# A change to a kernel

A Trainium2 kernel in raw Bass. Each change is traced through the code before it is run; then its result is given, and at the end why.

## The inputs

From the reference program:

~~~python
D_MODEL = 1024
BATCH = 1
SEQ = 256
DEPTH = 1
RET_HEADS = 4
RET_DK = 128
RET_DV = 256
RET_CHUNK = 128
ROPE_BASE = 10000.0
MOBA_HEADS = 8
MOBA_DH = 64
MOBA_BLOCK = 256
MOBA_TOPK = 3
MOBA_QBLOCK = 64
FFN_HIDDEN = ((8 * D_MODEL + 3 * 256 - 1) // (3 * 256)) * 256
RET_QK = RET_HEADS * RET_DK
RET_V = RET_HEADS * RET_DV
MOBA_W = MOBA_HEADS * MOBA_DH
IN_SPLITS = (RET_QK, RET_QK, RET_V, RET_V, MOBA_W, MOBA_W, MOBA_W, D_MODEL, D_MODEL)
IN_COLS = sum(IN_SPLITS)
RMS_EPS = 1e-6
GN_EPS = 1e-5
NEG = -1e30
DEPTH_2 = 2
N_A = DEPTH_2 // 2
N_B = DEPTH_2 - N_A
PLE_DIM = 256
FOX_HEADS = 16
FOX_HEAD_DIM = D_MODEL // FOX_HEADS
FOX_IN = 3 * D_MODEL + FOX_HEADS
FOX_GATE_BIAS = 3.0
MLA_HEADS = 16
QK_NOPE_DIM = 128
QK_ROPE_DIM = 64
V_HEAD_DIM = 128
Q_LORA_RANK = 384
KV_LORA_RANK = 256
ROPE_THETA = 10000.0
D_FF = 2816
BLOCK_Q = 128
LN_EPS = 1e-5
ALPHA = (2 * DEPTH_2) ** 0.25
BETA = (8 * DEPTH_2) ** -0.25
_drawn_inputs = setup_inputs
def setup_inputs(seed=0):
    out = dict(first_inputs(seed))
    for name, value in second_inputs(seed + 1).items():
        if name != "x":
            out[name + "_2"] = value
    return out
def setup_inputs(seed=0):
    import zlib
    import numpy as np
    out = dict(_drawn_inputs(seed))
    spreads = {}
    factors = {'norm1_w': 3.536,
     'q_norm_w': 8.0,
     'k_norm_w': 8.0,
     'norm2_w': 4.273,
     'ple_b_gate_2': 8.0,
     'fox_b_f_2': 44.36,
     'mla_q_norm_2': 8.0,
     'kv_norm_2': 8.0}
    for name, (base, spread) in spreads.items():
        noise = np.random.default_rng([zlib.crc32(name.encode()), seed]).standard_normal(out[name].shape)
        drawn = base * np.exp(spread * noise) if base else spread * noise
        out[name] = __import__('jax').numpy.asarray(drawn.astype(out[name].dtype))
    for name, factor in factors.items():
        out[name] = (out[name] * factor).astype(out[name].dtype)
    return out
~~~

## The kernel

This version passes the check below. Parts that the changes do not touch are left out, as marked.

~~~python
from contextlib import ExitStack
import math
import numpy as np
import concourse.bass as bass
from concourse import mybir
P = 128
T = 2
S = T * P
D = 1024
KD = D // P
CH = 512
RING = 3
HRING = 4
UNIT = 2048
# ... lines 15 to 18 left out
MOBA_H, MOBA_DH = 8, 64
FOX_H, FOX_DH = 16, 64
MLA_H, NOPE, ROPE_D, VD = 16, 128, 64, 128
QL, KVL = 384, 256
PLE = 256
RMS_EPS, LN_EPS, GN_EPS = 1e-6, 1e-5, 1e-5
ALPHA = float((2 * 2) ** 0.25)
# ... lines 26 to 53 left out
    for name, half in (("rope_ret", RET_DK // 2), ("rope_mla", ROPE_D // 2)):
# ... lines 55 to 60 left out
def weight_units(w):
# ... lines 62 to 65 left out
    def dense(stage, m, k0, kts, c0, n):
        rows = m[k0 * P:(k0 + kts) * P, c0:c0 + n].rearrange("(k p) n -> p k n", p=P)
# ... lines 68 to 73 left out
    def chunks(stage, m, k, c0, count, n=CH, per=4, first=0):
# ... lines 75 to 91 left out
    def fox_qk(j):
# ... lines 93 to 131 left out
def build(nc, dram, marks):
# ... lines 133 to 135 left out
    slots, before = [], []
# ... lines 137 to 156 left out
    with ExitStack() as ctx:
        def sb(name, cols, dt=F32):
            return ctx.enter_context(nc.sbuf_tensor(name, [P, cols], dt))
# ... lines 160 to 164 left out
        all_hi, all_lo = sb("w_hi", HRING * UNIT, F32R), sb("w_lo", HRING * UNIT, F32R)
        w_hi, w_lo = ([m[:, s * UNIT:(s + 1) * UNIT] for s in range(HRING)] for m in (all_hi, all_lo))
        x = sb("x", T * D)[:, :].rearrange("p (t n) -> p t n", t=T)
# ... lines 168 to 177 stand in the diff
        tanh = sb("tanh", T * CH)[:, :].rearrange("p (t n) -> p t n", t=T)
        gb = sb("gb", 2 * D)[:, :].rearrange("p (a n) -> p a n", a=2)
        ident = sb("ident", P)[:, :]
# ... lines 181 to 198 left out
        psum_e = sb("exp_sum", 8)[:, :]
        rsum = sb("exp_rsum", 4)[:, :]
# ... lines 201 to 209 left out
            def tiles(self, a, n):
                return self(a * n).rearrange("p (a n) -> p a n", a=a)
        common = Carve()
        pr = common.tiles(2, 384)
        pT = common.tiles(2, 384)
# ... lines 215 to 223 left out
        rv = c1.tiles(T, D)
        mqk = c1.tiles(4, 512)
# ... lines 226 to 232 stand in the diff
        sga = c1b.tiles(T, D)
        sgb = c1b.tiles(T, D)
        normed = c1b.tiles(T, D)
# ... lines 236 to 238 left out
        xt_gain = xt[:, :, S:S + 1]
        XT_PART = [(0, 2), (2, 4), (4, 8)]
# ... lines 241 to 254 stand in the diff
        qT = cm(2 * 4 * S).rearrange("p (b k n) -> p b k n", b=2, k=4)
        cp = carve()
        pp = cp.tiles(T, D)
        pz = cp.tiles(T, CH)
        pb = cp(D)
        low = ctx.enter_context(nc.psum_tensor("bank", [P, 4, CH], F32))[:, :, :]
        bank = [low[:, b] for b in range(4)]
        acc_t = ctx.enter_context(nc.psum_tensor("acc", [P, T, D], F32))
        acc = acc_t[:, :, :]
# ... lines 264 to 272 left out
        pe_done, act_done, dve_done = sem("pe_done"), sem("act_done"), sem("dve_done")
# ... lines 274 to 286 left out
        counts = {"pe_done": 0, "act_done": 0, "dve_done": 0}
# ... lines 288 to 294 left out
        def note(label, name, value):
            assert label not in found, label
            found[label] = (name, value)
        def need(eng, *label):
            if not marks:
                return
            name, value = marks[label]
            if seen.get((eng, name), 0) < value:
                seen[(eng, name)] = value
                ENG[eng].wait_ge(sems[name], value)
# ... lines 305 to 319 left out
        def _(sp):
# ... lines 321 to 337 left out
            def load_ffn(f):
                u0 = unit_at[f"ffn{f}"][0]
                gate, up, down = ffn_w[f]
                def columns(m, u_slot, need_lo, i):
# ... lines 342 to 344 left out
                    src = m.rearrange("(k p) n -> p k n", p=P)
# ... lines 346 to 368 left out
            while u < N_UNITS:
# ... lines 370 to 375 left out
                if u == 6:
                    for name, dst in CONSTS:
                        sp.dma_start(dst, const_src[name]).then_inc(const_loaded, 16)
# ... lines 379 to 386 left out
        def _(pool):
# ... lines 388 to 395 left out
            for u, unit in enumerate(units):
                if u == unit_at["ffn1"][0] + 2:
# ... lines 398 to 404 left out
                    for n, (rows, value) in enumerate(((fkz[64:66, 0], 1.0), (fkz[0:2, 1], 1.0), (fqz[64:P, 0], -1.0),
                                                       (fqz[0:64, 1], -1.0))):
                        pool.memset(rows, value * FOX_DH ** 0.5).then_inc(zeros_set, 1)
                        pool.wait_ge(zeros_set, 6 + n)
                if u in pool_units:
                    cols, s = unit[1] * unit[2] or UNIT, slots[u]
                    pool.wait_ge(w_hi_done, u + 1)
                    pool.tensor_tensor(w_lo[s][:, 0:cols], w_raw[u % RING][:, 0:cols], w_hi[s][:, 0:cols].bitcast(F32),
                                       ALU.subtract).then_inc(w_lo_done[u % RING], 1)
# ... lines 414 to 430 stand in the diff
            freed = {b: None for b in range(8)}
            def take(b, label):
                if freed[b]:
                    need("pe", *freed[b])
                freed[b] = label
            def transposes(b, free, label, pairs):
                take(b, free)
                for c, src in pairs:
                    mm = pe.matmul(bank[b][:, c:c + P], src, ident, is_transpose=True, start=True, stop=True)
                mm.then_inc(pe_done, mark("pe_done", *label))
# ... lines 441 to 518 left out
            def chunk(stage, banks, src=None, slot0=0, half=None, ready=None):
                c = Chunk(stage, banks, src, slot0, half, ready)
                c.run(*range(len(c.us)))
# ... lines 522 to 527 left out
            def unit_steps(stage, banks, **kw):
                c = Chunk(stage, banks, **kw)
                return [(lambda w=w: c.run(w)) for w in range(len(c.us))]
            def to_xT(site, src, qs_=(0, 1), b0=0, between=None, tiles=range(T)):
                for t in tiles:
                    if t and between:
                        between()
                    for q in qs_:
                        need("pe", *site_ready(site, t, q))
                        transposes(turn_bank(site, t, q, b0 + t * len(qs_) + q - qs_[0]), ("xT", site, t, q), ("T", site, t, q),
                                   [(j * P, src[:, t, (4 * q + j) * P:(4 * q + j + 1) * P]) for j in range(4)])
            def need_xT(site, qs_=(0, 1)):
                for t in range(T):
                    for q in qs_:
                        need("pe", "xT", site, t, q)
            def ffn(f, site, src=None, mid=None, kv_down=None, ahead=None):
# ... lines 544 to 688 left out
                for t in range(T):
                    down(u, u // RING + 1, hTh, hTl, False, False, (t,))
                    if t == 0:
# ... lines 692 to 700 stand in the diff
                        out = b[:, c0:c0 + (t + 1) * P]
                        terms = qk(h, t)
                        for j, (a, b_) in enumerate(terms):
# ... lines 704 to 723 stand in the diff
                        weigh(s - 2)
                    for work in fill.get(s, ()):
                        work()
# ... lines 727 to 734 left out
            def entry():
# ... lines 736 to 739 left out
                for u in range(2):
                    wh, wl = (m[slots[u]][:, :].rearrange("p (k n) -> p k n", k=4) for m in (w_hi, w_lo))
                    for half in range(2):
                        ks = range(4 * u + 2 * half, 4 * u + 2 * half + 2)
                        end = u == 1 and half == 1
                        hi, lo = ((w_hi_done, w_lo_done[u]) if half else (half_hi, half_lo))
                        for ts in ((0,), (1,)) if end else ((0, 1),):
                            pe.wait_ge(hi, 1 if half and not u else u + 1)
# ... lines 748 to 755 left out
                            pe.wait_ge(lo, 1 if half else u + 1)
# ... lines 757 to 801 left out
            ga0, ga1, gb1 = (unit_steps(f"{n}{c}", ((2, 3), (0, 1))[c]) for n, c in (("ga", 0), ("ga", 1), ("gb", 1)))
# ... lines 803 to 805 left out
                for t in range(T):
                    need("pe", "qkT", "mnorm", i, t)
# ... lines 808 to 825 stand in the diff
            moba_out1.run(0, tiles=(1,))
            w_o0.run(0, tiles=(0,))
            to_xT("mix", sga, (1,), b0=6)
# ... lines 829 to 836 left out
            ffn(0, 1, normed, ahead=lambda: to_xT("raw", x, (0,), b0=4, tiles=(0,)))
# ... lines 838 to 854 left out
            for l in range(2):
                def turn_ckv():
                    for t in range(T):
                        need("pe", "ckv", t)
                        take(6 + t, ("ckvT", t))
                        for c in range(3):
                            src = cq[:, t, c * P:(c + 1) * P] if c < 2 else kr[:, t, :]
# ... lines 862 to 902 left out
                if l == 0:
# ... lines 904 to 939 left out
                    def fox_qk(h, t):
                        need("pe", "fT", f"fox_q{h // 4}")
                        need("pe", "fT", f"fox_k{h // 4}")
# ... lines 943 to 963 stand in the diff
                    o1.run(1, tiles=(1,), part=0)
                    to_xT(3, x, (0,), b0=4, tiles=(0,))
                    o1.run(1, tiles=(1,), part=1)
                else:
# ... lines 968 to 980 left out
                    def uq(g, ms=(2, 0, 1)):
                        u = unit_at["uq"][g]
                        pe.wait_ge(w_lo_done[u % RING], u // RING + 1)
                        wh, wl = (w[slots[u]][:, 0:3 * QL].rearrange("p (k m n) -> p k m n", k=3, m=3)
                                  for w in (w_hi, w_lo))
# ... lines 986 to 995 stand in the diff
                                mm.then_inc(pe_done, mark("pe_done", "qrf", g))
# ... lines 997 to 1007 stand in the diff
                        need("pe", "qr", g)
                        return [(qT[:, g % 2, h % 2, tok(t)], kT[:, h, keys]),
# ... lines 1010 to 1012 left out
                    for c in range(4):
                        for i in range(2):
# ... lines 1015 to 1040 stand in the diff
                    ob1.run(1, tiles=(1,), part=0)
                    to_xT(7, x, (0,), b0=4, tiles=(0,))
# ... lines 1043 to 1072 left out
        def _(act):
# ... lines 1074 to 1077 left out
            def split_to(n):
                while split[0] < min(n, N_UNITS):
                    u = split[0]
                    cols = units[u][1] * units[u][2] or UNIT
                    act.wait_ge(w_loaded[u % RING], 32 * (u // RING + 1) - elsewhere(u))
                    if before[u] >= 0:
                        act.wait_ge(w_used, before[u] + 1)
                    raw, hi = w_raw[u % RING][:, 0:cols], w_hi[slots[u]][:, 0:cols]
                    if units[u][0] == "fox_f":
                        raw, hi, _, both = gate_weights(u)
                        nc.scalar.activation(both, w_raw[u % RING][:, 0:KD * 64].rearrange("p (k n) -> p k n", k=KD),
                                             ACT.Copy, scale=0.0).then_inc(act_done, mark("act_done"))
                        act.wait_ge(act_done, counts["act_done"])
                    nc.scalar.activation(hi, raw, ACT.Copy).then_inc(w_hi_done, 1)
                    split[0] += 1
# ... lines 1093 to 1095 left out
            def go(label, out, in_, func=ACT.Copy, **kw):
                nc.scalar.activation(out, in_, func, **kw).then_inc(act_done, mark("act_done", *label))
            def xT_evac(site, qs_=(0, 1), slot0=0, b0=0, scale=1.0, tiles=range(T)):
                for t in tiles:
                    for q in qs_:
                        need("act", "T", site, t, q)
                        b = turn_bank(site, t, q, b0 + t * len(qs_) + q - qs_[0])
                        go(("xTh", site, t, q), xTh[:, slot0 + 4 * q:slot0 + 4 * q + 4, t * P:(t + 1) * P],
                           bank[b].rearrange("p (k n) -> p k n", k=4), scale=scale)
            def load_norm(site):
# ... lines 1106 to 1108 left out
                act.dma_start(gb[:, 0, :], bcast_rows(g, D)).then_inc(gb_loaded, 16)
                if b is not None:
                    act.dma_start(gb[:, 1, :], bcast_rows(b, D)).then_inc(gb_loaded, 16)
# ... lines 1112 to 1145 left out
            def load_p(l):
                if l:
                    need("act", "pT", l - 1)
                act.dma_start(pin, dram["pT"][l].rearrange("(k p) n -> p k n", p=P)).then_inc(p_loaded, 16)
            def ffn(f, mid=None):
# ... lines 1151 to 1168 left out
                def hT_round(i, used, dst):
# ... lines 1170 to 1172 left out
                    nc.scalar.activation(dst, hid, ACT.Copy).then_inc(hT_hi, 1)
# ... lines 1174 to 1193 left out
                nc.scalar.activation(hTh, bank[5].rearrange("p (k n) -> p k n", k=2), ACT.Copy).then_inc(hT_hi, 1)
# ... lines 1195 to 1202 left out
            def attention(name, heads, fill):
                def exps(h):
                    need("act", "soft", name, h)
# ... lines 1206 to 1216 stand in the diff
                    if s < heads:
# ... lines 1218 to 1223 stand in the diff
                    go(label if a else (), kz[rows, a, j, cols], src[rows])
            def copy_chunk(stage, banks, dst, kw=lambda t: {}):
# ... lines 1226 to 1272 left out
            for n, stage in enumerate(("mq0", "mk0")):
                ahead(stage)
                for t in range(T):
                    need("act", "full", stage, t)
                    go(("ev", stage, t), mqk[:, 2 * n + t], bank[2 * n + t], **whole_root(t))
                    act.wait_ge(act_done, counts["act_done"])
# ... lines 1279 to 1299 left out
            for i in range(2):
                for t in range(T):
                    need("act", "qkTf", "mnorm", i, t)
                    src = bank[4 + 2 * i + t].rearrange("p (k n) -> p k n", k=4)
# ... lines 1304 to 1308 left out
            def keep_gate(n, c):
                stage, dst = f"{n}{c}", {"ga": sga, "gb": sgb}[n]
# ... lines 1311 to 1316 left out
            attention("moba", MOBA_H,
                      {0: [lambda: keep_gate("ga", 0)], 1: [lambda: split_to(unit_at["ga1"][0] + RING)],
                       2: [lambda: keep_gate("ga", 1)], 3: [lambda: split_to(unit_at["gb0"][0] + RING)],
                       4: [lambda: xT_evac("ret", (0,), slot0=8)], 5: [lambda: keep_gate("gb", 0)],
# ... lines 1321 to 1327 stand in the diff
            xT_evac("mix", (1,), slot0=8, b0=6, scale=0.5)
            split_to(unit_at["ffn0"][0] + 1)
# ... lines 1330 to 1335 left out
            for l in range(2):
# ... lines 1337 to 1370 left out
                if l == 0:
# ... lines 1372 to 1378 left out
                    act.wait_ge(act_done, counts["act_done"])
# ... lines 1380 to 1383 left out
                    def keep_turned(stage, b):
# ... lines 1385 to 1387 left out
                        src = bank[b].rearrange("p (k n) -> p k n", k=2)
# ... lines 1389 to 1391 left out
                    for a in range(2):
                        for dst in (fkz[64 - 64 * a:65 - 64 * a, a], fqz[65 - 64 * a:66 - 64 * a, a]):
                            act.dma_start(dst, fg[a::2, 1]).then_inc(gates_placed, 16)
# ... lines 1395 to 1400 left out
                    u5, uo = unit_at["fox_v5"][0], unit_at["fox_o0"][0]
                    fill = {}
# ... lines 1403 to 1412 stand in the diff
                    act.dma_start(norm_c[:, 0:QL], bcast_rows(dram["q_norm"], QL)).then_inc(aux_loaded, 16)
                    ahead("dq0")
# ... lines 1415 to 1425 left out
                    def keep_q(g):
                        need("act", "qnf", g)
# ... lines 1428 to 1451 stand in the diff
                root_table()
                norm_and_turn(3 + 4 * l, early=unit_at[f"ffn{2 + 2 * l}"][0] + 2, b0=4)
# ... lines 1454 to 1456 left out
                act.dma_start(pb, bcast_rows(dram["ple_b"][l], D)).then_inc(aux_loaded, 16)
                if l == 0:
                    load_p(1)
                def keep_ple_p(c):
# ... lines 1461 to 1464 left out
                    act.wait_ge(act_done, counts["act_done"])
# ... lines 1466 to 1501 left out
                act.wait_ge(act_done, counts["act_done"])
# ... lines 1503 to 1505 left out
                if l:
                    act.wait_ge(act_done, counts["act_done"])
# ... lines 1508 to 1511 left out
                act.wait_ge(act_done, counts["act_done"])
# ... lines 1513 to 1517 left out
                act.wait_ge(act_done, counts["act_done"])
# ... lines 1519 to 1526 left out
                act.wait_ge(act_done, counts["act_done"])
# ... lines 1528 to 1537 left out
        def _(dve):
            ENG["dve"] = dve
            split = [0]
            def split_to(n):
                while split[0] < min(n, N_UNITS):
                    u = split[0]
                    if u not in pool_units:
                        dve.wait_ge(w_hi_done, u + 1)
                        if units[u][0] == "fox_f":
                            raw, hi, low_part, _ = gate_weights(u)
                            nc.vector.tensor_tensor(low_part, raw, hi.bitcast(F32), ALU.subtract)\
                                .then_inc(w_lo_done[u % RING], 1)
                        else:
                            lo(u, units[u][1] * units[u][2] or UNIT)
                    split[0] += 1
            def lo(u, cols=UNIT):
# ... lines 1554 to 1559 left out
            def did(ins, *label):
                ins.then_inc(dve_done, mark("dve_done", *label))
            def settle():
                dve.wait_ge(dve_done, counts["dve_done"])
# ... lines 1564 to 1578 left out
            def xT_evac(site, qs_=(0, 1), slot0=0, b0=0, scale=None, tiles=range(T)):
                for t in tiles:
                    for q in qs_:
                        need("dve", "xTh", site, t, q)
                        b = turn_bank(site, t, q, b0 + t * len(qs_) + q - qs_[0])
                        sl = (slice(None), slice(slot0 + 4 * q, slot0 + 4 * q + 4), slice(t * P, (t + 1) * P))
                        src = bank[b].rearrange("p (k n) -> p k n", k=4)
                        if scale is None:
                            did(nc.vector.tensor_tensor(xTl[sl], src, xTh[sl].bitcast(F32), ALU.subtract),
                                "xT", site, t, q)
                        else:
                            did(nc.vector.scalar_tensor_tensor(out=xTl[sl], in0=src, scalar=scale,
                                                               in1=xTh[sl].bitcast(F32), op0=ALU.mult,
                                                               op1=ALU.subtract), "xT", site, t, q)
# ... lines 1593 to 1597 left out
            def norm_and_turn(site, finish, rms=False, b0=0, late=None, centred=None, scaled=None, late_too=None):
# ... lines 1599 to 1624 left out
                def part(t, q):
# ... lines 1626 to 1669 left out
            def ffn(f, alpha, mid=None):
                u0 = unit_at[f"ffn{f}"][0]
                g0 = f * FI
                half = 0.5 if f == 0 else 0.25
                sums0 = f * (FI - 1)
                ups0 = f * (FI - 2)
                def add_crosses(done, b, dst, copied, summed):
                    dve.wait_ge(copied, done)
                    nc.vector.tensor_tensor(halves(dst), low[:, b:b + 2, 0:S], halves(dst), ALU.add).then_inc(summed, 1)
                def hidden(i, gate):
                    dve.wait_ge(tanh_done, i + (g0 + 1))
                    nc.vector.scalar_tensor_tensor(out=hid, in0=halves(tanh[:, 0]), scalar=1.0, in1=gate,
                                                   op0=ALU.add, op1=ALU.mult).then_inc(hid_part, 1)
                def hidden_up(i, up):
                    dve.wait_ge(hid_part, i + (g0 + 1))
                    nc.vector.scalar_tensor_tensor(out=hid, in0=hid, scalar=half, in1=up,
                                                   op0=ALU.mult, op1=ALU.mult).then_inc(hid_done, 1)
                def halves(a):
                    return a.rearrange("p (k n) -> p k n", k=2)
                def hT_rest(i, hh, hl):
                    dve.wait_ge(hT_hi, i + (g0 + 1))
                    nc.vector.tensor_tensor(hl, hid, hh.bitcast(F32), ALU.subtract).then_inc(hT_lo, 1)
# ... lines 1692 to 1721 left out
                nc.vector.tensor_tensor(hTl, halves(bank[5]), hTh.bitcast(F32), ALU.subtract).then_inc(hT_lo, 1)
# ... lines 1723 to 1728 left out
                def finish(t):
                    for n in range(2):
# ... lines 1731 to 1737 stand in the diff
                        need("dve", "exp", name, h - 4)
                    s, b = 2 * (h % 4), bank[4 + h % 2]
                    if h == 0:
                        dve.wait_ge(zeros_set, 1)
                    if h >= 2:
                        need("dve", "PT", name, h - 2)
                    for t in range(T):
                        c = slice(0, P) if t == 0 else slice(P, 3 * P)
# ... lines 1746 to 1767 stand in the diff
                    need("dve", "xTh", 0, k)
                    did(nc.vector.scalar_tensor_tensor(out=xTl[:, k, :], in0=xt[:, k, 0:S], scalar=xt_gain[:, k],
# ... lines 1770 to 1774 left out
            def half_unit(u, n):
# ... lines 1776 to 1781 left out
                nc.vector.tensor_tensor(w_lo[slots[u]][:, cols], w_raw[u][:, cols], w_hi[slots[u]][:, cols].bitcast(F32),
                                        ALU.subtract).then_inc(w_lo_done[u] if n else half_lo, 1)
# ... lines 1784 to 1876 left out
            def gated(n, t):
# ... lines 1878 to 1901 left out
            split_to(unit_at["ga0"][0] + RING)
            fill = {s: [lambda u=u: split_to(u + RING)] for s, u in
# ... lines 1904 to 1913 stand in the diff
                    need("dve", "full", f"ret_out{n}", t)
                    m = sga[:, t, n * CH:(n + 1) * CH]
# ... lines 1916 to 1930 left out
            def update(stage, alpha, banks=(0, 1)):
                for t in range(T):
# ... lines 1933 to 1943 stand in the diff
                did(nc.vector.tensor_tensor(cTl[:, 0:2, :], pin,
                                            cTh[:, 0:2, :].bitcast(F32), ALU.subtract), "pT", l)
            def add_chunk(stage, n, t, banks, alpha):
                need("dve", "full", f"{stage}{n}", t)
                add(t, n, alpha, bank[banks[t]], "ev", f"{stage}{n}", t)
            ahead("w_o0")
            norm_and_turn(1, update("w_o", 1.0), rms=True, b0=4)
            finish = ffn(0, 1.0)
            for t in range(T):
                finish(t)
            for l in range(2):
# ... lines 1955 to 1993 left out
                if l == 0:
# ... lines 1995 to 2003 left out
                    need("dve", "fln")
                    did(nc.vector.tensor_tensor_scan(fg[:, 1], fg[:, 0], fg[:, 3], 0.0, ALU.add, ALU.subtract), "cumf")
# ... lines 2006 to 2020 stand in the diff
                    for t in range(T):
                        need("dve", "cqstd", t)
# ... lines 2023 to 2035 left out
                    def turn_rope(g):
                        need("dve", "qrf", g)
                        if g >= 2:
                            need("dve", "S", "mla", 2 * g - 3)
                        for h in range(2):
# ... lines 2041 to 2070 stand in the diff
                norm_and_turn(site, add_ffn, late=lambda: split_to(u0 + 4))
                split_to(u0 + 5)
# ... lines 2073 to 2148 left out
~~~

## The check

Each version is built for the chip and then run in the instruction-level simulator with its race detector on. The run must end, and the outputs must be finite and agree with the reference within bounds. A version can fail by a data race, a semaphore race, a deadlock, NaN or inf, wrong values, a read of memory that it has not written, or a refusal by the build. The simulator fills memory that was never written with NaN and refuses most reads of bytes that still belong to an earlier tile.

## Change 1, to the kernel above

~~~diff
--- before.py
+++ after.py
@@ -168,10 +168,9 @@
         xT = sb("xT", 16 * 2 * S, F32R)[:, :].rearrange("p (k a n) -> p k a n", k=16, a=2)
         xTh, xTl = xT[:, :, 0], xT[:, :, 1]
         cqTh, cqTl = xTh[:, 13:16], xTl[:, 13:16]
-        cTh = sb("cTh", 3 * S, F32R)[:, :].rearrange("p (k n) -> p k n", k=3)
-        cTl = sb("cTl", 3 * S, F32R)[:, :].rearrange("p (k n) -> p k n", k=3)
-        hTh = sb("hTh", 2 * S, F32R)[:, :].rearrange("p (k n) -> p k n", k=2)
-        hTl = sb("hTl", 2 * S, F32R)[:, :].rearrange("p (k n) -> p k n", k=2)
+        sTh = sb("sTh", 5 * S, F32R)[:, :].rearrange("p (k n) -> p k n", k=5)
+        sTl = sb("sTl", 5 * S, F32R)[:, :].rearrange("p (k n) -> p k n", k=5)
+        cTh, cTl, hTh, hTl = sTh[:, 0:3], sTl[:, 0:3], sTh[:, 3:5], sTl[:, 3:5]
         hLh, hLl = xTh[:, 8:10], xTl[:, 8:10]
         hid = sb("hid", 2 * S)[:, :].rearrange("p (k n) -> p k n", k=2)
         norm_c = hid.rearrange("p k n -> p (k n)")[:, 0:QL]
@@ -226,7 +225,6 @@
         mqT = c1.tiles(4, S)
         mv = c1.tiles(T, 512)
         mkz = c1(2 * 4 * S).rearrange("p (a k n) -> p a k n", a=2, k=4)
-        mo = mqk.rearrange("p (b t) n -> p b t n", b=2)[:, 0]
         rtmp = arena[:, 0:512]
         c1b = carve()
         ro = c1b.tiles(T, D)
@@ -241,14 +239,11 @@
         cf = carve()
         fv = cf.tiles(T, D)
         fg = decay.rearrange("p h n -> p (h n)")[0:FOX_H, 0:4 * S].rearrange("p (a n) -> p a n", a=4)
-        fo = cf.tiles(T, D)
         fkz, fqz = (cf(2 * 8 * S).rearrange("p (a k n) -> p a k n", a=2, k=8) for _ in "kq")
         cm = carve()
         kT = cm.tiles(MLA_H, S)
         vv = cm.tiles(T, MLA_H * VD)
-        cq_ = cm(2 * 512)
-        cq = cq_[:, 0:T * QL].rearrange("p (t n) -> p t n", t=T)
-        mlo = cq_.rearrange("p (b t n) -> p b t n", b=2, t=T)
+        cq = cm.tiles(T, QL)
         kr = arena[:, 0:T * 2 * ROPE_D].rearrange("p (t n) -> p t n", t=T)
         rope_q = cm.tiles(2, S)
         krT = cm(S)
@@ -414,17 +409,26 @@
         def gb_count(site):
             return 16 if site < 2 else 32 * site - 16
         def site_ready(site, t, q):
-            return {"ret": ("gated", q, t), "moba": ("o", "moba", MOBA_H - 1), "mix": ("ev", f"moba_out{q}", t),
-                    "fox": ("o", "fox", 8 * q + 7), "raw": ("ffn_out", 0, t)}.get(site, ("norm", site, t, q))
-        TURN_BANK = {4: (4, 5, 6, 7), 8: (4, 5, 6, 7), 5: (6, 7, 0, 1)}
+            return {"ret": ("gated", q, t), "mix": ("ev", f"moba_out{q}", t),
+                    "raw": ("ffn_out", 0, t)}.get(site, ("norm", site, t, q))
+        def head_place(name, h):
+            if name == "mla":
+                return slice(0, P), h
+            return slice(64 * (h % 2), 64 * (h % 2) + 64), h // 2 + (8 if name == "fox" else 0)
+        def out_bank(name, h):
+            return 7 if name == "moba" or h % 2 == 0 else 3
+        TURN_BANK = {3: (4, 0, 6, 7), 4: (4, 5, 6, 7), 7: (4, 7, 6, 5), 8: (4, 5, 6, 7), 5: (6, 7, 0, 1)}
         def turn_bank(site, t, q, b):
             return TURN_BANK[site][2 * t + q] if site in TURN_BANK else b
         LAST_BANK = [3, 2]
-        O_BANK = [2, 3, 2, 3, 2, 1, 0, 1]
         def q_bank(g):
             return 0 if g else 4
-        FOX_FILL = {0: [("fox_q2", 2, 1)], 1: [("fox_k2", 3, 0)], 2: [("fox_k2", 3, 1)], 7: [("fox_q3", 2, 0)],
-                    8: [("fox_q3", 2, 1)], 9: [("fox_k3", 3, 0)], 10: [("fox_k3", 3, 1)]}
+        def rope_bank(g):
+            return (2 - g % 2) if g else 5
+        OA_BANK, OB_BANK = ((2, 1), (0, 4)), ((5, 1), (2, 0))
+        FOX_FILL = {0: [("fox_q2", 2, 1)], 1: [("fox_k2", 2, 0)], 2: [("fox_k2", 2, 1)], 7: [("fox_q3", 2, 0)],
+                    8: [("fox_q3", 2, 1)], 9: [("fox_k3", 2, 0)], 10: [("fox_k3", 2, 1)]}
+        FOX_BANK = (2, 5)
         @block.tensor
         def _(pe):
             ENG["pe"] = pe
@@ -692,9 +696,9 @@
                         pe.wait_ge(hT_lo, g0 + FI)
                     down(u + 1, (u + 1) // RING + 1, hLh, hLl, False, True, (t,), ahead if t else None)
                 note(("ffn_full", f, 1, 1), "w_used", u + 2)
-            def attention(name, heads, qk, v, dv, fill):
+            def attention(name, heads, qk, v, fill, lead):
                 def scores(h):
-                    take(4 + h % 2, ("soft", name, h))
+                    take(4 + h % 2, ("weights", name, h))
                     b = bank[4 + h % 2]
                     for t in range(T):
                         c0 = t * P
@@ -704,20 +708,22 @@
                             mm = pe.matmul(out, a, b_, start=j == 0, stop=j == len(terms) - 1)
                     mm.then_inc(pe_done, mark("pe_done", "S", name, h))
                 def turn(h):
-                    need("pe", "exp", name, h)
+                    need("pe", "weights", name, h)
                     transposes(6, ("pT", name, h), ("PT", name, h),
                                [(c * P, pr[:, h % 2, c * P:(c + 1) * P]) for c in range(3)])
                 def weigh(h):
-                    take(7, ("o", name, h))
+                    take(out_bank(name, h), ("o", name, h))
                     need("pe", "pT", name, h)
-                    b, p = bank[7], pT[:, h % 2]
-                    pe.matmul(b[:, 0:dv], p[:, 0:P], v(h, 0), start=True, stop=True)
-                    pe.matmul(b[:, dv:2 * dv], p[:, P:2 * P], v(h, 0), start=True, stop=False)
-                    pe.matmul(b[:, dv:2 * dv], p[:, 2 * P:3 * P], v(h, 1), start=False, stop=True)\
+                    out, p = bank[out_bank(name, h)][:, 0:S], pT[:, h % 2]
+                    pe.matmul(out, v(h, 0), p[:, 0:S], start=True, stop=False)
+                    pe.matmul(out[:, P:S], v(h, 1), p[:, S:S + P], start=False, stop=True)\
                         .then_inc(pe_done, mark("pe_done", "PV", name, h))
                 for s in range(heads + 2):
                     if s < heads:
                         scores(s)
+                    else:
+                        for work in lead.get(s, ()):
+                            work()
                     if 1 <= s <= heads:
                         turn(s - 1)
                     if s >= 2:
@@ -808,18 +814,17 @@
             need("pe", "ev", "mv0", 1)
             pe.wait_ge(zeros_set, 3)
             attention("moba", MOBA_H, lambda h, t: [(mqT[:, h // 2, tok(t)], mkz[:, h % 2, h // 2, 0:(t + 1) * P])],
-                      lambda h, t: mv[:, t, h * MOBA_DH:(h + 1) * MOBA_DH], MOBA_DH,
+                      lambda h, t: mv[:, t, h // 2 * P:(h // 2 + 1) * P],
                       {0: [ga0[1]], 1: [ga1[0]], 2: [ga1[1]], 3: [lambda: gb0.run(0)],
                        4: [lambda: gb0.run(1, tiles=(0,)), lambda: to_xT("ret", ro, (0,))],
                        5: [lambda: gb0.run(1, tiles=(1,))],
-                       6: [lambda: to_xT("ret", ro, (1,), b0=2)], 7: [gb1[0]], 8: [gb1[1]]})
+                       6: [lambda: to_xT("ret", ro, (1,), b0=2)], 7: [gb1[0]]}, {8: [gb1[1]]})
             need_xT("ret")
             chunk("ret_out0", (2, 3), slot0=8)
-            to_xT("moba", mo, (0,), b0=4)
             chunk("ret_out1", (0, 1), slot0=8)
-            need_xT("moba", (0,))
-            chunk("moba_out0", (0, 1))
-            moba_out1 = Chunk("moba_out1", (2, 3))
+            need("pe", "o", "moba", MOBA_H - 1)
+            chunk("moba_out0", (0, 1), src=(sTh, sTl))
+            moba_out1 = Chunk("moba_out1", (2, 3), src=(sTh, sTl))
             w_o0 = Chunk("w_o0", (0, 1), slot0=8, ready="mix")
             moba_out1.run(0, tiles=(0,))
             to_xT("mix", sga, (0,), b0=4)
@@ -943,21 +948,17 @@
                         return [(fqz[:, h % 2, h // 2, tok(t)], fkz[:, h % 2, h // 2, 0:(t + 1) * P])]
                     def fox_v(h, t):
                         need("pe", "ev", f"fox_v{4 + h // 8}", 1)
-                        return fv[:, t, h * FOX_DH:(h + 1) * FOX_DH]
+                        return fv[:, t, h // 2 * P:(h // 2 + 1) * P]
                     v5 = Chunk("fox_v5", (0, 1))
-                    o0, o1 = (Chunk(f"fox_o{c}", b, ready="fox") for c, b in ((0, (0, 1)), (1, (2, 3))))
+                    o0, o1 = (Chunk(f"fox_o{c}", b, slot0=8, ready="fox") for c, b in ((0, (0, 1)), (1, FOX_BANK)))
                     fill = {s: [lambda n=n, b=b, m=m: turned(n, b, (m,)) for n, b, m in a] for s, a in FOX_FILL.items()}
                     for n in range(4):
                         fill[3 + n] = [lambda n=n: v5.run(n // 2, tiles=(n % 2,))]
-                    fill |= {11: [lambda: to_xT("fox", fo, (0,), tiles=(0,))], 12: [lambda: o0.run(0, tiles=(0,), part=0)],
-                             13: [lambda: to_xT("fox", fo, (0,), tiles=(1,)), lambda: o0.run(0, tiles=(0,), part=1)], 14: [lambda: o0.run(0, tiles=(1,))],
-                             15: [lambda: o1.run(0, tiles=(0,))], 16: [lambda: o1.run(0, tiles=(1,), part=0)],
-                             17: [lambda: o1.run(0, tiles=(1,), part=1)]}
-                    attention("fox", FOX_H, fox_qk, fox_v, FOX_DH, fill)
-                    for t in range(T):
-                        need("pe", *site_ready("fox", t, 1))
-                        transposes(4 + t, ("xT", "fox", t, 1), ("T", "fox", t, 1),
-                                   [(j * P, fo[:, t, (4 + j) * P:(5 + j) * P]) for j in range(4)])
+                    def half(o, t, n):
+                        return lambda: o.run(0, tiles=(t,), part=n)
+                    fill |= {11: [half(o0, 0, 0)], 12: [half(o0, 0, 1)], 13: [half(o0, 1, 0)], 14: [half(o0, 1, 1)],
+                             15: [half(o1, 0, 0)], 16: [half(o1, 1, 0)], 17: [half(o1, 1, 1)]}
+                    attention("fox", FOX_H, fox_qk, fox_v, fill, {16: [half(o1, 0, 1)]})
                     o0.run(1, tiles=(0,))
                     o1.run(1, tiles=(0,))
                     o0.run(1, tiles=(1,))
@@ -986,10 +987,10 @@
                         b = q_bank(g)
                         for m in ms:
                             if m == 2:
-                                take(b + 1, ("qr", g))
+                                take(rope_bank(g), ("qr", g))
                             elif m == 0:
                                 take(b, ("qn", g))
-                            out = bank[b + 1][:, 0:S] if m == 2 else bank[b][:, m * S:(m + 1) * S]
+                            out = bank[rope_bank(g)][:, 0:S] if m == 2 else bank[b][:, m * S:(m + 1) * S]
                             for j in range(3):
                                 mm = mm3(out, wh[:, j, m], wl[:, j, m], cqTh[:, j], cqTl[:, j], j == 0, j == 2)
                             if m == 2:
@@ -997,11 +998,6 @@
                             elif m == 1:
                                 mm.then_inc(w_used, 1)
                                 note(("qnf", g), "w_used", u + 1)
-                    def turn_o(g):
-                        need("pe", "o", "mla", 2 * g + 1)
-                        transposes(O_BANK[g], ("oT", g), ("oTf", g),
-                                   [(j * S + t * P, mlo[:, g % 2, t, j * VD:(j + 1) * VD])
-                                    for t in range(T) for j in range(2)])
                     def mla_qk(h, t):
                         g, keys = h // 2, slice(0, (t + 1) * P)
                         need("pe", "qn", g)
@@ -1015,26 +1011,22 @@
                             need("pe", "kT", c, i)
                             need("pe", "vv", c, i)
                     fill = {s: [] for s in range(MLA_H + 2)}
-                    for g in range(7):
-                        fill[2 * g + 4].append(lambda g=g: turn_o(g))
                     fill[0].append(lambda: uq(1, (1,)))
                     for g in range(2, 8):
                         fill[2 * g - 3].append(lambda g=g: uq(g, (2, 0)))
                         fill[2 * g - 2].append(lambda g=g: uq(g, (1,)))
-                    oa = [unit_steps(f"mla_oa{c}", (3, 2)) for c in range(2)]
-                    fill[13] += [lambda: [need("pe", "oT", g) for g in range(4)], oa[0][0]]
-                    fill[15].append(oa[0][1])
-                    fill[16].append(oa[1][0])
-                    fill[17].append(oa[1][1])
-                    attention("mla", MLA_H, mla_qk, lambda h, t: vv[:, t, h * VD:(h + 1) * VD], VD, fill)
-                    ob0, ob1 = (Chunk(f"mla_ob{c}", b, slot0=8) for c, b in ((0, (4, 5)), (1, (2, 3))))
-                    turn_o(7)
-                    need("pe", "oT", 4)
-                    need("pe", "oT", 5)
+                    oa0, oa1 = (Chunk(f"mla_oa{c}", OA_BANK[c]) for c in range(2))
+                    fill[13] += [lambda: need("pe", "o", "mla", 7), lambda: oa0.run(0, tiles=(0,))]
+                    fill[14].append(lambda: oa0.run(0, tiles=(1,)))
+                    fill[15].append(lambda: oa0.run(1))
+                    fill[17].append(lambda: oa1.run(1))
+                    attention("mla", MLA_H, mla_qk, lambda h, t: vv[:, t, h * VD:(h + 1) * VD], fill,
+                              {16: [lambda: oa1.run(0)]})
+                    ob0, ob1 = (Chunk(f"mla_ob{c}", b, slot0=8) for c, b in enumerate(OB_BANK))
+                    need("pe", "o", "mla", 11)
                     ob0.run(0)
                     ob1.run(0)
-                    need("pe", "oT", 6)
-                    need("pe", "oT", 7)
+                    need("pe", "o", "mla", 15)
                     ob0.run(1, tiles=(0,))
                     ob1.run(1, tiles=(0,))
                     ob0.run(1, tiles=(1,))
@@ -1206,11 +1198,19 @@
                     s = 2 * (h % 4)
                     for t in range(T):
                         c = slice(0, P) if t == 0 else slice(P, 3 * P)
-                        go(("exp", name, h) if t else (), pr[:, h % 2, c], pr[:, h % 2, c], ACT.Exp,
+                        go(("exp", name, h) if t else (), bank[4 + h % 2][:, c], pr[:, h % 2, c], ACT.Exp,
                            bias=negmax[:, s + t:s + t + 1], scale=-1.0, accum_out=psum_e[:, s + t:s + t + 1])
                 def turned(h):
                     need("act", "PT", name, h)
                     go(("pT", name, h), pT[:, h % 2], bank[6][:, 0:3 * P])
+                def keep_o(h):
+                    need("act", "PV", name, h)
+                    rows, k = head_place(name, h)
+                    dst = (sTh if name == "moba" else xTh)[rows, k, :]
+                    go(("oh", name, h), dst, bank[out_bank(name, h)][rows, 0:S])
+                    if name == "fox" and h % 8 == 7:
+                        for t in range(T):
+                            note(("xTh", "fox", t, h // 8), "act_done", counts["act_done"])
                 for s in range(heads + 3):
                     for work in fill.get(s - 1, ()):
                         work()
@@ -1218,6 +1218,8 @@
                         exps(s)
                     if 1 <= s <= heads:
                         turned(s - 1)
+                    if 2 <= s < heads + 2:
+                        keep_o(s - 2)
             def keep_keys(label, kz, j, cols, src):
                 for a in range(2):
                     rows = slice(64 * a, 64 * a + 64)
@@ -1321,7 +1323,6 @@
                        6: [lambda: xT_evac("ret", (1,), slot0=8, b0=2)],
                        7: [lambda: split_to(unit_at["gb1"][0] + RING)], 8: [lambda: keep_gate("gb", 1)]})
             ahead("ret_out0")
-            xT_evac("moba", (0,), b0=4)
             for stage in ("ret_out1", "moba_out0", "moba_out1"):
                 ahead(stage)
             xT_evac("mix", (0,), slot0=8, b0=4, scale=0.5)
@@ -1403,10 +1404,8 @@
                     for at, a in FOX_FILL.items():
                         fill[at] = [lambda n=n, b=b, m=m: keep_turned(n, b) if m else ahead(n) for n, b, m in a]
                     fill |= {3: [lambda: split_to(u5 + RING)], 4: [lambda: ahead("fox_v5")], 6: [lambda: keep_fv(5, 0)],
-                             11: [lambda: xT_evac("fox", (0,), tiles=(0,))], 12: [lambda: split_to(uo + 3)],
-                             13: [lambda: xT_evac("fox", (0,), tiles=(1,))], 15: [lambda: split_to(uo + 4)]}
+                             12: [lambda: split_to(uo + 3)], 15: [lambda: split_to(uo + 4)]}
                     attention("fox", FOX_H, fill)
-                    xT_evac("fox", (1,), b0=4)
                     keep_p(0)
                     split_to(unit_at["ffn2"][0] + 1)
                 else:
@@ -1428,24 +1427,18 @@
                         if g >= 2:
                             need("act", "S", "mla", 2 * g - 3)
                         go(("qn", g), qT[:, g % 2, 0:2, :], bank[q_bank(g)].rearrange("p (k n) -> p k n", k=2))
-                    def keep_oT(g):
-                        need("act", "oTf", g)
-                        go(("oTh", g), xTh[:, 2 * g:2 * g + 2, :], bank[O_BANK[g]].rearrange("p (k n) -> p k n", k=2))
                     keep_kv(3, keys=False)
                     ahead("uq", 0)
                     keep_q(0)
                     ahead("uq", 1)
                     fill = {s: [] for s in range(MLA_H + 2)}
                     fill[0].append(lambda: keep_q(1))
-                    for g in range(7):
-                        fill[2 * g + 4].append(lambda g=g: keep_oT(g))
                     for g in range(2, 8):
                         fill[2 * g - 3].append(lambda g=g: ahead("uq", g))
                         fill[2 * g - 2].append(lambda g=g: keep_q(g))
                     for s, (c, k) in zip((13, 15, 16, 17), ((0, 0), (0, 1), (1, 0), (1, 1))):
                         fill[s].append(lambda c=c, k=k: split_to(unit_at[f"mla_oa{c}"][k] + RING))
                     attention("mla", MLA_H, fill)
-                    keep_oT(7)
                     split_to(unit_at["mla_ob1"][1] + 1)
                     keep_p(1)
                 split_to(unit_at[f"ffn{2 + 2 * l}"][0] + 1)
@@ -1731,7 +1724,7 @@
                         need("dve", "ffn_full", f, t, n)
                         add(t, n, alpha, acc[:, t, n * CH:(n + 1) * CH], *(("ffn_out", f, t) if n else ()))
                 return finish
-            def attention(name, heads, out, dv, fill):
+            def attention(name, heads, fill):
                 def soft(h):
                     need("dve", "S", name, h)
                     if h >= 4:
@@ -1746,22 +1739,34 @@
                         did(nc.vector.tensor_tensor_reduce(pr[:, h % 2, c], b[:, c], mask[:, P - t * P:], -SCALE[name],
                                                            3e38, ALU.add, ALU.min, negmax[:, s + t:s + t + 1]),
                             *(("soft", name, h) if t else ()))
-                def gather(h):
-                    need("dve", "PV", name, h)
+                def weights(h):
+                    need("dve", "exp", name, h)
                     s, r = 2 * (h % 4), 2 * (h % 2)
                     did(nc.vector.reciprocal(rsum[:, r:r + 2], psum_e[:, s:s + 2]))
                     settle()
                     for t in range(T):
-                        did(nc.vector.tensor_scalar(out(h, t), bank[7][:, t * dv:(t + 1) * dv],
-                                                    rsum[:, r + t:r + t + 1], None, ALU.mult),
-                            *(("o", name, h) if t else ()))
+                        c = slice(0, P) if t == 0 else slice(P, 3 * P)
+                        did(nc.vector.tensor_scalar(pr[:, h % 2, c], bank[4 + h % 2][:, c], rsum[:, r + t:r + t + 1], None,
+                                                    ALU.mult),
+                            *(("weights", name, h) if t else ()))
+                def rest_o(h):
+                    need("dve", "oh", name, h)
+                    rows, k = head_place(name, h)
+                    hi, lo = (m[rows, k, :] for m in ((sTh, sTl) if name == "moba" else (xTh, xTl)))
+                    did(nc.vector.tensor_tensor(lo, bank[out_bank(name, h)][rows, 0:S], hi.bitcast(F32), ALU.subtract), "o", name, h)
+                    if name == "fox" and h % 8 == 7:
+                        for t in range(T):
+                            note(("xT", "fox", t, h // 8), "dve_done", counts["dve_done"])
                 for s in range(heads + 3):
                     if s < heads:
                         soft(s)
-                    for work in fill.get(s - 1, ()):
+                        weights(s)
+                    for work in fill.get(s - 1, ()) if s >= heads else ():
                         work()
                     if 2 <= s < heads + 2:
-                        gather(s - 2)
+                        rest_o(s - 2)
+                    for work in fill.get(s - 1, ()) if s < heads else ():
+                        work()
             SCALE = {"moba": MOBA_DH ** -0.5, "fox": FOX_DH ** -0.5, "mla": (NOPE + ROPE_D) ** -0.5}
             def rest_xt(n):
                 for k in range(*XT_PART[n]):
@@ -1904,10 +1909,8 @@
                     zip((0, 1, 2, 3, 4, 7, 8), [*unit_at["ga0"], *unit_at["ga1"], *unit_at["gb0"], *unit_at["gb1"]][1:])}
             fill[5] = [lambda: xT_evac("ret", (0,), slot0=8)]
             fill[6] = [lambda: xT_evac("ret", (1,), slot0=8, b0=2)]
-            attention("moba", MOBA_H, lambda h, t: mo[:, t, h * MOBA_DH:(h + 1) * MOBA_DH], MOBA_DH,
-                      fill)
+            attention("moba", MOBA_H, fill)
             ahead("ret_out0")
-            xT_evac("moba", (0,), b0=4)
             for n in range(2):
                 ahead(f"ret_out{n}")
                 for t in range(T):
@@ -1933,11 +1936,11 @@
                     add_chunk(stage, 0, t, banks, alpha)
                 split_to(unit_at[f"{stage}1"][-1] + 2)
                 return lambda t: add_chunk(stage, 1, t, (2, 3), alpha)
-            def by_tile(stage, alpha, banks=(0, 1)):
+            def by_tile(stage, alpha, banks=(0, 1), others=(2, 3)):
                 split_to(unit_at[f"{stage}1"][-1] + 2)
                 def finish(t):
                     add_chunk(stage, 0, t, banks, alpha)
-                    add_chunk(stage, 1, t, (2, 3), alpha)
+                    add_chunk(stage, 1, t, others, alpha)
                 return finish
             def rest_p(l):
                 need("dve", "pTh", l)
@@ -2006,15 +2009,11 @@
                     ahead("fox_q0")
                     ahead("fox_k0")
                     uo = unit_at["fox_o0"][0]
-                    attention("fox", FOX_H, lambda h, t: fo[:, t, h * FOX_DH:(h + 1) * FOX_DH], FOX_DH,
-                              {8: [lambda: split_to(uo + 1)], 10: [lambda: split_to(uo + 2)],
-                               11: [lambda: xT_evac("fox", (0,), tiles=(0,))],
-                               13: [lambda: xT_evac("fox", (0,), tiles=(1,))], 14: [lambda: split_to(uo + 3)],
-                               16: [lambda: split_to(uo + 4)]})
-                    xT_evac("fox", (1,), b0=4)
+                    attention("fox", FOX_H, {8: [lambda: split_to(uo + 1)], 10: [lambda: split_to(uo + 2)],
+                                             14: [lambda: split_to(uo + 3)], 16: [lambda: split_to(uo + 4)]})
                     rest_p(0)
                     split_to(unit_at["ffn2"][0] + 1)
-                    finish = by_tile("fox_o", ALPHA)
+                    finish = by_tile("fox_o", ALPHA, others=FOX_BANK)
                 else:
                     ahead("dq0")
                     dve.wait_ge(aux_loaded, 32)
@@ -2041,30 +2040,22 @@
                             rows = slice(64 * h, 64 * h + 64)
                             for a in range(2):
                                 did(nc.vector.tensor_tensor(qT[64 * a:64 * a + 64, g % 2, 2 + h],
-                                                            bank[q_bank(g) + 1][rows, 0:S], rope_q[rows, a], ALU.mult),
+                                                            bank[rope_bank(g)][rows, 0:S], rope_q[rows, a], ALU.mult),
                                     *(("qr", g) if (h, a) == (1, 1) else ()))
-                    def rest_oT(g):
-                        need("dve", "oTh", g)
-                        did(nc.vector.tensor_tensor(xTl[:, 2 * g:2 * g + 2, :],
-                                                    bank[O_BANK[g]].rearrange("p (k n) -> p k n", k=2),
-                                                    xTh[:, 2 * g:2 * g + 2, :].bitcast(F32), ALU.subtract), "oT", g)
                     dve.wait_ge(rope_q_loaded, 16)
                     turn_rope(0)
                     turn_rope(1)
                     fill = {s: [] for s in range(MLA_H + 2)}
-                    for g in range(7):
-                        fill[2 * g + 4].append(lambda g=g: rest_oT(g))
                     for g in range(2, 8):
                         fill[2 * g - 3].append(lambda g=g: turn_rope(g))
-                    fill[15] += [lambda t=t: add_chunk("mla_oa", 0, t, (3, 2), ALPHA) for t in range(T)]
+                    fill[15] += [lambda t=t: add_chunk("mla_oa", 0, t, OA_BANK[0], ALPHA) for t in range(T)]
                     fill[16].append(lambda: ahead("mla_oa1", 0))
-                    fill[17] += [lambda t=t: add_chunk("mla_oa", 1, t, (3, 2), ALPHA) for t in range(T)]
+                    fill[17] += [lambda t=t: add_chunk("mla_oa", 1, t, OA_BANK[1], ALPHA) for t in range(T)]
                     fill[17].append(lambda: ahead("mla_oa1"))
-                    attention("mla", MLA_H, lambda h, t: mlo[:, (h // 2) % 2, t, (h % 2) * VD:(h % 2 + 1) * VD], VD, fill)
-                    rest_oT(7)
+                    attention("mla", MLA_H, fill)
                     split_to(unit_at["mla_ob1"][1] + 1)
                     rest_p(1)
-                    finish = by_tile("mla_ob", 1.0, (4, 5))
+                    finish = by_tile("mla_ob", 1.0, *OB_BANK)
                 norm_and_turn(3 + 4 * l, finish, b0=4)
                 add_ffn = ffn(2 + 2 * l, ALPHA)
                 u0, site = unit_at[f"ple_p{l}"][0], 4 + 4 * l
~~~

### Trace

1. Hunks in order.
 - Allocations: `cTh/cTl/hTh/hTl` become views of new `sTh/sTl` (5 slots). `mo`, `fo` and `mlo` go. `fkz/fqz` move down 2048 columns, and `rope_q` and `krT` move down 256.
 - Tables: `head_place`, `out_bank`, `rope_bank`, `OA_BANK`, `OB_BANK`, `FOX_BANK`, `TURN_BANK[3]` and `[7]`; `FOX_FILL` uses bank 2 only.
 - PE attention: label "weights" frees banks 4/5, `weigh` produces the transposed output, and `lead` is new. The transposes of moba, fox and mla outputs are removed.
 - ACT: Exp writes PSUM banks 4/5, and `keep_o` writes the high part to sT/xT.
 - DVE: `weights` normalises before the transpose, `rest_o` writes the low part, and fill order changes. `by_tile` takes banks.

2. Does the transposed product have the right shape? `pT` holds three blocks: q0 by k0, q1 by k0, q1 by k1. `pe.matmul(out, v(h, 0), p[:, 0:S], start=True...)` covers both query tiles with k0, and `out[:, P:S]` with `p[:, S:S + P]` adds k1 for q1. The first matmul's start clears the bank and sets all 256 columns, so the second accumulates on 128..255. The output has 128 rows. For moba and fox, v spans a head pair (`h // 2 * P`), and rows `64 * (h % 2)` select the head. For h=15 in fox, v columns are 896..1023, rows 64..127, slot 15. Correct.

3. Bank 4/5 chain for head h: PE scores, DVE `soft` reads the bank and writes `pr`, ACT waits "soft" and writes Exp into the same bank, DVE `need("dve", "exp", name, h)` reads it and rewrites `pr`. Two engines on one bank would collide, but each handoff waits on the t=1 label. Scores(h+2) calls `take(4 + h % 2, ...)`, which waits "weights" of h. ScalarE writes fp32 to PSUM, which the Trainium skill's PSUM page allows. The transpose waits "weights", and `soft(h+2)` waits "PT" h before overwriting `pr`.

4. Could the reciprocal be read stale by the scale? `settle()` stands between them, closing the same-engine read-after-write. `psum_e` slot h%4 is rewritten by exp(h+4), which waits soft(h+4), later on DVE than reciprocal(h).

5. Output banks. Moba: weigh(h) in bank 7 waits "o" h-1, issued by DVE at step h+1; PE needs it at step h+2. Fox and mla alternate 7/3. `keep_o` waits "PV", and `rest_o` waits "oh" before reading the same bank. In `rest_o` one input is PSUM and one is SBUF, on equal rows.

6. sT in moba uses slots 0..3, overlapping `cTh` and one `hTh` slot. The chunks `moba_out0/1` read it after `need("pe", "o", "moba", MOBA_H - 1)`, and the label follows "oh" on DVE. ffn 0's `hTh` writes follow later PE matmuls, and printed `cTl` writes for pT come after fox. No earlier clash appears in print.

7. Fox output in xT slots 8..15: projections use the default slots 0..7. `note(("xT", "fox", t, h // 8), ...)` replaces the label that the `ready="fox"` chunks need, set at h=7 and h=15. The o0 run at fill 11 needs head 7, finished in DVE step 9. For mla, slots 13..15 overlap `cqTh`, last read by `uq(7)` at fill 12; head 13 is weighed at step 15 and kept only after "PV". Ordered by PE program order plus that wait.

8. Does moving `fkz/fqz` hit live data? Pool's memset happens at `unit_at["ffn1"][0] + 2`. If `c1b` starts where `cf` does, the newly overlaid `sga` was last read by PE for "mix", before ffn 0; the later-read `normed` was already overlaid. The `pb` DMA now lands in `fkz`, but ACT issues it after norm 3, behind the whole fox output. Pool's own waits are left out.

9. Banks outside attention. Fox o1 tile 1 takes bank 5 at fill 16, after `turn(15)` has waited "weights" 15. Site 3 avoids bank 5: (4,0,6,7), bank 0 being drained by the add before norm. In mla the rope banks are 5,1,2,1,2,1,2,1. oa0 takes 2 and 1 after `turn_rope(6)` and `turn_rope(7)` (DVE steps 10 and 12). oa1 takes 0 (qn 7, ACT step 13) and 4 (weights 14). ob takes (5,1) and (2,0) after the oa adds. Site 7's (4,7,6,5) ends with bank 5, drained by ob0 tile 0. `by_tile("mla_ob", 1.0, *OB_BANK)` agrees.

10. Deadlock over fills. DVE step s now does soft, weights, rest_o(s-2), then fill(s-1) while s is below heads. ACT's fill(s-1) precedes exps(s), so it must not need DVE's fill(s-1). Moba: ACT fill 1 rounds up to gb0[0], whose raw slot needs lo of ga0[1], done before attention by `split_to(unit_at["ga0"][0] + RING)`. ACT fill 7 needs gb0[1], whose low part Pool makes, not a DVE fill. The lead at 8 (gb1[1]) has its high part from ACT fill 5 and its low part from Pool. Fox: the lead at 16 uses the unit that fill 15 already used. FOX_FILL bank 2: `fox_k2` at PE step 1 waits `keep_turned` of `fox_q2`, the first work of ACT step 1, needing only PE fill 0. No cycle.

11. Mla lead at 16: `oa1.run(0)` now precedes `weigh(14)`. Could it wait on the low part of oa1[0]? DVE's `ahead("mla_oa1", 0)` is at step 17, behind `rest_o(14)`, which needs PV 14. If that call alone makes this low part, PE and DVE block each other. But DVE also has no printed split for oa0 before `add_chunk("mla_oa", 0, ...)` needs oa0 complete, so another engine (`pool_units`) makes those. Likewise `ahead("mla_oa1")` stands after the oa1 add, so the call is a look-ahead rather than the supply of its own last unit. The `pool_units` list and `ahead` are left out; no printed line shows DVE owning oa1[0]. High parts are ready: ACT fill 13 rounds through oa1[0].

12. End of mla: DVE step 16 adds oa0 (full at PE fill 15), then rest_o(14); step 17 ahead, then rest_o(15); step 18 adds oa1, full at PE fill 17. ACT step 17 needs w_used of oa0[0], given at fill 14. All advance, provided step 11 holds.

13. No printed line breaks ordering, values or legality. The riskiest new access is Exp written into the score bank, closed by the "soft", "exp" and "weights" waits. The residual risk is a hang at the mla lead in step 16, resting on left-out lines. The forecast is a pass.

Verdict before the run: it passes the check (chance of passing: 75 in 100).

### Result

The version passed the check. It also gave the right result on a Trainium2 chip.

## Why change 1 passed

A near version failed with a data race:

~~~text
PsumBankConflict: PSUM bank conflict (core 0): DVE READ(acc) and the earlier Activation WRITE(acc) both use PSUM bank 4, partitions 0-31, and nothing orders them: the earlier instruction is Activation instruction #72 and engine DVE is only synchronized with Activation instructions through #71.
Prior Instruction I-6369 : ACT Activation out=[dt.float32@acc_set+128:[[2048, 128], [1, 256]], dt.float32@exp_sum_set+1:[[8, 128], [1, 1]]] in=[dt.float32@arena_set+128:[[13824, 128], [1, 256]], dt.float32@negmax_set+1:[[8, 128], [1, 1]], -1, 0] func=ActivationFunctionType.Exp  update:S[act_done]++1
[cut]
~~~

From that version to this one:

~~~diff
--- before.py
+++ after.py
@@ -1199,5 +1199,5 @@
                     for t in range(T):
                         c = slice(0, P) if t == 0 else slice(P, 3 * P)
-                        go(("exp", name, h, t), bank[4 + h % 2][:, c], pr[:, h % 2, c], ACT.Exp,
+                        go(("exp", name, h) if t else (), bank[4 + h % 2][:, c], pr[:, h % 2, c], ACT.Exp,
                            bias=negmax[:, s + t:s + t + 1], scale=-1.0, accum_out=psum_e[:, s + t:s + t + 1])
                 def turned(h):
@@ -1729,5 +1729,5 @@
                     need("dve", "S", name, h)
                     if h >= 4:
-                        need("dve", "exp", name, h - 4, 1)
+                        need("dve", "exp", name, h - 4)
                     s, b = 2 * (h % 4), bank[4 + h % 2]
                     if h == 0:
@@ -1741,10 +1741,10 @@
                             *(("soft", name, h) if t else ()))
                 def weights(h):
+                    need("dve", "exp", name, h)
                     s, r = 2 * (h % 4), 2 * (h % 2)
+                    did(nc.vector.reciprocal(rsum[:, r:r + 2], psum_e[:, s:s + 2]))
+                    settle()
                     for t in range(T):
                         c = slice(0, P) if t == 0 else slice(P, 3 * P)
-                        need("dve", "exp", name, h, t)
-                        did(nc.vector.reciprocal(rsum[:, r + t:r + t + 1], psum_e[:, s + t:s + t + 1]))
-                        settle()
                         did(nc.vector.tensor_scalar(pr[:, h % 2, c], bank[4 + h % 2][:, c], rsum[:, r + t:r + t + 1], None,
                                                     ALU.mult),
~~~

The change sends the Exp into PSUM: `go(("exp", name, h) if t else (), bank[4 + h % 2][:, c], pr[:, h % 2, c], ACT.Exp, ...)`. The t=0 pass fills columns 0..127 and the t=1 pass columns 128..383 of one bank, and VectorE then reads that bank. The easiest break was to let VectorE start on the first part too early.

Only the t=1 activation carries the label here, and `need("dve", "exp", name, h)` stands before the reciprocal and both `tensor_scalar` reads. VectorE therefore reads after ScalarE's last write to the bank.

The near version labelled each t and waited with `need("dve", "exp", name, h, t)` inside the loop. Its message shows Activation #72 writing `acc_set+128`, 256 columns, with `exp_sum_set+1`: the t=1 Exp. DVE was synchronized only through #71, which is the t=0 Exp. The cut message does not name the DVE instruction; it is likely the t=0 `tensor_scalar` reading columns 0..127.

The deciding rule is in the message, which reports a conflict by bank and partitions (bank 4, partitions 0-31). The Trainium skill's PSUM page agrees: two engines on one bank and quadrant collide even at disjoint columns. The near version on a chip: not run.

The trace in hindsight. Step 3 decided it: "each handoff waits on the t=1 label" is exactly what the near version lacked.

Step 9 is false in part: "ob takes (5,1) and (2,0) after the oa adds". `OA_BANK` holds 2, 1, 0 and 4, so bank 5 has no oa add. Its last holder is head 15, an odd head, and the label "weights" 15 frees it.

Step 11 left a doubt, whether `oa1.run(0)` in the lead could block on its low part. Its answer through `pool_units` was a guess over left-out lines. The pass shows that no hang occurs, but not which engine makes that part.

Step 8 rested on where the carves start, and step 10 on units lying one after another; both are left out. The clean run found no fault there.

To carry over. When an intermediate moves from SBUF into a PSUM bank that one engine fills in several instructions, check that the other engine's first access waits for the last of those writes, because disjoint columns of one bank and quadrant still collide.
